# A change to a kernel

A Trainium2 kernel in Tile for eight cores. Each change is traced through the code before it is run; then its result is given, and at the end why.

## The inputs

From the reference program:

~~~python
D_MODEL = 1024
BATCH = 1
SEQ = 512
DEPTH = 1
N_GROUPS_A = 8
GROUP_DIM_A = 64
WIDTH_A = N_GROUPS_A * GROUP_DIM_A
CHUNK = 128
N_HEADS_B = 8
HEAD_DIM_B = 64
WIDTH_B = N_HEADS_B * HEAD_DIM_B
MOBA_BLOCK = 256
MOBA_TOPK = 3
Q_BLOCK = 64
ROPE_THETA = 10000.0
D_FF = 2816
CONV_WIDTH = 3
DEEPNORM_ALPHA = (2.0 * DEPTH) ** 0.25
DEEPNORM_BETA = (8.0 * DEPTH) ** -0.25
LN_EPS = 1e-5
PROJ_WIDTH = 2 * WIDTH_A + 3 * WIDTH_B + 2 * D_MODEL
kernel_name = "hybrid_sgu_moba_convffn_deepnorm"
_first_inputs = setup_float32
_narrow_inputs = setup_float32
~~~

The reference program's inputs, by name, type and shape, before any split over the cores:

~~~text
x: bfloat16 [1, 512, 1024]
w_in: bfloat16 [1, 1024, 4608]
b_gate: bfloat16 [1, 2048]
sgu_ln_g: bfloat16 [1, 512]
sgu_ln_b: bfloat16 [1, 512]
w_spatial: bfloat16 [1, 8, 128, 128]
b_spatial: bfloat16 [1, 8, 128]
w_branch_a: bfloat16 [1, 512, 1024]
w_branch_b: bfloat16 [1, 512, 1024]
w_out: bfloat16 [1, 1024, 1024]
ln1_g: bfloat16 [1, 1024]
ln1_b: bfloat16 [1, 1024]
w_up: bfloat16 [1, 1024, 5632]
conv_w: bfloat16 [1, 3, 5632]
conv_b: bfloat16 [1, 5632]
w_down: bfloat16 [1, 2816, 1024]
ln2_g: bfloat16 [1, 1024]
ln2_b: bfloat16 [1, 1024]
~~~

## The kernel

This version passes the check below.

~~~python
import numpy as np
import ml_dtypes
from concourse import mybir
import concourse.bass as bass
from concourse.libnrt import CoreAddress, get_dma_mask_from_physical, logical_to_physical_core_id
ALU = mybir.AluOpType
ACTF = mybir.ActivationFunctionType
AX = mybir.AxisListType
BF = mybir.dt.bfloat16
F32 = mybir.dt.float32
G8 = [list(range(8))]
CORES = ("core_a", "core_b", "hbm")
ALPHA = 2.0 ** 0.25
EPS = 1e-5
NEG = -1e30
W_O_FIRST = 2
W_O_ORDER = (0, 2, 4, 6, 1, 3, 5, 7)
DEPTH_Q = 4
def input_shard_spec():
    return {
        "sgu_ln_g": (None, CORES),
        "sgu_ln_b": (None, CORES),
        "w_spatial": (None, CORES, None, None),
        "b_spatial": (None, CORES, None),
        "b_gate": (None, CORES),
        "w_down": (None, None, "hbm"),
        "ln2_g": (None, "hbm"),
        "ln2_b": (None, "hbm"),
    }
def _consts():
    half = 32
    inv = 10000.0 ** (-np.arange(half, dtype=np.float64) / half)
    ang = (np.arange(512, dtype=np.float64)[:, None] * inv[None, :]).reshape(4, 128, 32).transpose(1, 0, 2)
    cos, sin = np.cos(ang), np.sin(ang)
    c1 = np.concatenate([cos.reshape(128, 128), sin.reshape(128, 128)], 1)
    ind = np.zeros((6, 4, 128))
    for v in range(2):
        for h in range(2):
            ind[2 * v + h, v, h * 64:(h + 1) * 64] = 1.0
        ind[4 + v, 2 + v] = 1.0
    return [a.astype(ml_dtypes.bfloat16) for a in (c1, ind.reshape(6, 512))]
def kernel(tc, ins, outs):
    nc = tc.nc
    out = outs[0]
    c1_np, ind_np = _consts()
    c1_d = nc.inline_tensor(c1_np, name="const_one")
    ind_d = nc.inline_tensor(ind_np, name="const_ind")
    with tc.sbuf_pool(name="sb", bufs=1) as sb, tc.psum_pool(name="ps", bufs=1) as pp:
        def T(shape, dt, name):
            return sb.tile(shape, dt, name=name)
        def PS(shape, dt, name, tag="mm"):
            return pp.tile(shape, dt, name=name, tag=tag, bufs={"mm": 4, "tr": 2, "acc": 2}[tag])
        def after(a, b):
            tc.add_manual_dep(a.ins, b.ins.name,
                              mybir.DependencyInfo(mybir.DependencyClass.NoSync, mybir.DependencyReason.DATA), reason="order")
        last = {}
        def seq(eng, ins):
            if eng in last:
                after(ins, last[eng])
            last[eng] = ins
            return ins
        ident_t = T([128, 128], BF, "ident")
        ident = ident_t[:]
        nc.vector.memset(ident, 0.0)
        def select(t, cols, pattern, base, cm, op, fill):
            nc.gpsimd.affine_select(out=t[:, cols], in_=t[:, cols], pattern=pattern, compare_op=op, fill=fill, base=base,
                                    channel_multiplier=cm)
        every = slice(0, 128)
        select(ident_t, every, [[-1, 128]], 0, 1, ALU.not_equal, 1.0)
        xb = T([128, 4, 1024], BF, "xb")
        xin = ins["x"][0].rearrange("(t p) n -> p t n", p=128)
        for t in range(2):
            nc.sync.dma_start(out=xb[:, t, :], in_=xin[:, t, :])
        pid = nc.sync.partition_id()
        pid_v = nc.vector.partition_id()
        pid_g = nc.gpsimd.partition_id()
        dum = T([128, 8], F32, "dum")
        nc.vector.memset(dum[:], 0.0)
        dumo = T([128, 8], F32, "dumo")
        nc.scalar.activation(out=dumo[:], in_=dum[:], func=ACTF.Gelu)
        win = ins["w_in"][0].rearrange("(k p) n -> p k n", p=128)
        w_va = T([128, 8, 128], BF, "w_va")
        nc.sync.dma_start(out=w_va[:, :, 0:64], in_=win[:, :, bass.ds(pid * 64 + 512, 64)])
        nc.sync.dma_start(out=w_va[:, :, 64:128], in_=win[:, :, bass.ds(pid * 64, 64)])
        for t in range(2, 4):
            nc.sync.dma_start(out=xb[:, t, :], in_=xin[:, t, :])
        w_qk = T([128, 8, 128], BF, "w_qk")
        nc.sync.dma_start(out=w_qk[:, :, 0:64], in_=win[:, :, bass.ds(pid * 64 + 1024, 64)])
        nc.sync.dma_start(out=w_qk[:, :, 64:128], in_=win[:, :, bass.ds(pid * 64 + 1536, 64)])
        c1 = T([128, 256], BF, "c1")
        nc.sync.dma_start(out=c1[:], in_=c1_d[:])
        cs = T([128, 8, 2, 32], BF, "cs")
        csf = cs[:].rearrange("p (v t) q f -> p v (t q) f", v=2)
        cosv, sinv = csf[:, 0], csf[:, 1]
        fifo = []
        def bulk(o, i, hold=None):
            d = seq("sp", nc.sync.dma_start(out=o, in_=i))
            if hold is not None:
                tc.add_manual_dep(d.ins, hold.ins.name,
                                  mybir.DependencyInfo(mybir.DependencyClass.Sync, mybir.DependencyReason.DATA),
                                  reason="after the exchange")
            if len(fifo) >= DEPTH_Q:
                tc.add_manual_dep(d.ins, fifo[-DEPTH_Q].ins.name,
                                  mybir.DependencyInfo(mybir.DependencyClass.Sync, mybir.DependencyReason.DATA),
                                  reason="queue depth")
            fifo.append(d)
        rows = T([8, 352], BF, "rows")
        rowa = T([16, 128], BF, "rowa")
        nc.vector.memset(rowa[:], 0.0)
        nc.gpsimd.dma_start(out=rowa[0:2, :], in_=ins["b_gate"][0].rearrange("(g n) -> g n", g=2))
        nc.gpsimd.dma_start(out=rowa[2:3, :], in_=ins["b_spatial"][0])
        w_g = T([128, 8, 256], BF, "w_g")
        for k in range(0, 8, 4):
            bulk(w_g[:, k:k + 4, :], win[:, k:k + 4, bass.ds(pid * 256 + 2560, 256)])
        w_v = T([128, 8, 64], BF, "w_v")
        nc.sync.dma_start(out=w_v[:], in_=win[:, :, bass.ds(pid * 64 + 2048, 64)])
        for i, (o, nm) in enumerate(((0, "conv_w"), (3, "conv_w"), (6, "conv_b"), (7, "conv_b"))):
            off = 0 if i in (0, 2) else 2816
            src = ins["conv_w"][0] if i < 2 else ins["conv_b"]
            n = 3 if i < 2 else 1
            nc.sync.dma_start(out=rows[o:o + n, :], in_=src[0:n, bass.ds(pid * 352 + off, 352)])
        w_a = T([128, 4, 1024], BF, "w_a")
        wav = ins["w_branch_a"][0].rearrange("(k p) n -> p k n", p=128)
        w_b = T([128, 4, 1024], BF, "w_b")
        wbv = ins["w_branch_b"][0].rearrange("(k p) n -> p k n", p=128)
        for k in range(4):
            bulk(w_a[:, k, :], wav[:, k, :])
        for k in range(4):
            bulk(w_b[:, k, :], wbv[:, k, :])
        w_o = T([128, 8, 1024], BF, "w_o")
        wov = ins["w_out"][0].rearrange("(k p) n -> p k n", p=128)
        for k in W_O_ORDER[:W_O_FIRST]:
            bulk(w_o[:, k, :], wov[:, k, :])
        ind = T([6, 512], BF, "ind")
        nc.gpsimd.dma_start(out=ind[:], in_=ind_d[:])
        lnr = T([6, 512], BF, "lnr")
        for v, nm in enumerate(("ln1_g", "ln1_b")):
            nc.gpsimd.dma_start(out=lnr[2 * v:2 * v + 2, :], in_=ins[nm][0].rearrange("(h n) -> h n", h=2))
            nc.gpsimd.dma_start(out=lnr[4 + v:5 + v, :], in_=ins["ln2" + nm[3:]][0:1, :])
        wsp = T([128, 128], BF, "wsp")
        nc.gpsimd.dma_start(out=wsp[:], in_=ins["w_spatial"][0, 0])
        gs = T([128, 64], BF, "gs")
        nc.gpsimd.dma_start(out=gs[:], in_=ins["sgu_ln_g"][0:1, :].to_broadcast([128, 64]))
        bs_ = T([128, 64], BF, "bs_")
        nc.gpsimd.dma_start(out=bs_[:], in_=ins["sgu_ln_b"][0:1, :].to_broadcast([128, 64]))
        st2 = T([128, 8, 12], F32, "st2")
        V = T([128, 4, 65], BF, "V")
        nc.gpsimd.memset(V[:, :, 64:65], 1.0)
        nhalf = T([128, 4], F32, "nhalf")
        nc.gpsimd.memset(nhalf[:], -0.5)
        epsc = T([128, 1], F32, "epsc")
        nc.gpsimd.memset(epsc[:], EPS / ALPHA ** 2)
        fac = T([128, 8], F32, "fac")
        nc.gpsimd.memset(fac[:], 1.0)
        nc.gpsimd.memset(fac[:, 3:6], 1.0 / ALPHA)
        nc.gpsimd.memset(fac[:, 7:8], 1.0 / ALPHA)
        def bcast(name, o, i, kind, pat, sizes=None):
            with tc.collective(replica_groups=G8, shared_outs=[o], sems=1, stream=name) as cc:
                (recv,) = cc.sems
                inc = cc.remote_dma_broadcast_einops(o, i, remote_sem=recv, sizes=sizes, **{kind: pat})
                trig = cc.last_trigger
                cc.wait_inc(recv, inc, acquire=[o])
            return trig
        warm = T([128, 512], BF, "warm")
        nc.vector.memset(warm[:], 0.0)
        ps_wm = PS([128, 512], F32, "ps_wm")
        def fill(n, ps=None):
            for _ in range(n):
                f = nc.tensor.matmul((ps or ps_wm)[:], lhsT=warm[:, 0:128], rhs=warm[:], start=True, stop=True)
            return f
        maskq_t, trilt_t = (T([128, 128], BF, n) for n in ("maskq", "trilt"))
        maskq, trilt = maskq_t[:], trilt_t[:]
        swap = T([128, 128], F32, "swap")
        for t, v in ((maskq_t, 0.0), (trilt_t, 1.0), (swap, 0.0)):
            nc.vector.memset(t[:], v)
        qkT = T([128, 2, 512], BF, "qkT")
        nc.vector.memset(qkT[64:128, :, :], 0.0)
        y_all = T([128, 2, 8, 256], BF, "y_all")
        nc.vector.memset(y_all[:], 0.0)
        def mm(*a, **k):
            return seq("pe", nc.tensor.matmul(*a, **k))
        def tp(*a, **k):
            return seq("pe", nc.tensor.transpose(*a, **k))
        class _V:
            def __getattr__(self, name):
                return lambda *a, **k: seq("dve", getattr(nc.vector, name)(*a, **k))
        dv = _V()
        def fill(n):
            for _ in range(n):
                mm(ps_wm[:], lhsT=warm[:, 0:128], rhs=warm[:], start=True, stop=True)
        fill(6)
        xT = T([128, 8, 512], BF, "xT")
        vu = T([128, 4, 128], BF, "vu")
        st = T([128, 4, 6], F32, "st")
        def x_transposes(t):
            tok = slice(t * 128, t * 128 + 128)
            for kh in range(2):
                ps_x = PS([128, 4, 128], BF, f"ps_x{t}{kh}", "mm" if t & 1 else "tr")
                for k in range(4):
                    kk = kh * 4 + k
                    tp(ps_x[:, k, :], xb[:, t, kk * 128:(kk + 1) * 128], ident)
                if kh == 0:
                    dv.tensor_copy(out=xT[:, kh * 4:kh * 4 + 4, tok], in_=ps_x[:])
                else:
                    seq("act", nc.scalar.copy(out=xT[:, kh * 4:kh * 4 + 4, tok], in_=ps_x[:]))
        def vu_mm(t):
            tok = slice(t * 128, t * 128 + 128)
            ps_vu = PS([128, 128], F32, f"ps_vu{t}", "acc")
            for k in range(8):
                mm(ps_vu[:], lhsT=xT[:, k, tok], rhs=w_va[:, k, :], start=k == 0, stop=k == 7)
            return ps_vu
        def vu_out(t, ps_vu):
            seq("act", nc.scalar.activation(out=vu[:, t, :], in_=ps_vu[:], func=ACTF.Gelu))
            dv.bn_stats(out=st[:, t, :], in_=vu[:, t, 0:64])
        x_transposes(0)
        x_transposes(1)
        fill(3)
        vu_out(0, vu_mm(0))
        vu_out(1, vu_mm(1))
        x_transposes(2)
        fill(1)
        x_transposes(3)
        pv = vu_mm(2)
        vu_out(2, pv)
        vu_out(3, vu_mm(3))
        st_all = T([128, 8, 24], F32, "st_all")
        bcast("agst", st_all[:], st[:].rearrange("p a b -> p (a b)"), "repeat", "R p f -> S p R f")
        select(maskq_t, every, [[-1, 128]], 0, 1, ALU.is_ge, NEG)
        select(trilt_t, every, [[1, 128]], 0, -1, ALU.is_ge, 0.0)
        select(swap, slice(0, 64), [[-1, 64]], -64, 1, ALU.not_equal, 1.0)
        select(swap, slice(64, 128), [[-1, 64]], 0, 1, ALU.not_equal, 1.0)
        xs = T([128, 8, 64], BF, "xs")
        nc.gpsimd.tensor_copy(out=xs[:], in_=xT[:, :, bass.ds(pid_g * 64, 64)])
        nc.scalar.activation(out=dumo[:], in_=vu[:, 3, 0:8], func=ACTF.Exp)
        c1v = c1[:].rearrange("p (a f) -> p a f", f=32)
        dv.tensor_scalar(out=cs[:, :, 0, :], in0=c1v, scalar1=0.125, scalar2=None, op0=ALU.mult)
        dv.tensor_copy(out=cs[:, :, 1, :], in_=c1v)
        qkr = T([128, 4, 2, 64], BF, "qkr")
        ps_qks = []
        ps_ra = PS([128, 16], BF, "ps_ra", "acc")
        for t2 in range(2):
            if t2:
                tp(ps_ra[:], rowa[:], ident[0:16, 0:16])
            ps_qk = PS([128, 2, 128], F32, f"ps_qk{t2}")
            for t in range(2):
                tok = slice((t2 * 2 + t) * 128, (t2 * 2 + t) * 128 + 128)
                for k in range(8):
                    mm(ps_qk[:, t, :], lhsT=xT[:, k, tok], rhs=w_qk[:, k, :], start=k == 0, stop=k == 7)
            ps_qks.append(ps_qk)
        seq("act", nc.scalar.activation(out=dumo[:], in_=vu[:, 3, 0:8], func=ACTF.Exp))
        bgh = T([128, 3], F32, "bgh")
        seq("act", nc.scalar.activation(out=bgh[:, 0:2], in_=ps_ra[:, 0:2], func=ACTF.Copy, scale=0.5))
        seq("act", nc.scalar.copy(out=bgh[:, 2:3], in_=ps_ra[:, 2:3]))
        for t2 in range(2):
            tt = slice(t2 * 2, t2 * 2 + 2)
            tq = slice(t2 * 4, t2 * 4 + 4)
            qv = ps_qks[t2][:].rearrange("p t (q h f) -> p (t q) h f", h=2, f=32)
            rc = T([128, 4, 2, 32], BF, f"rc{t2}")
            rsn = T([128, 4, 2, 32], BF, f"rsn{t2}")
            dv.tensor_mul(out=rc[:], in0=qv, in1=cosv[:, tq, :].unsqueeze(2).to_broadcast([128, 4, 2, 32]))
            dv.tensor_mul(out=rsn[:], in0=qv, in1=sinv[:, tq, :].unsqueeze(2).to_broadcast([128, 4, 2, 32]))
            rc5 = rc[:]
            rs5 = rsn[:]
            o5 = qkr[:, tt, :, :].rearrange("p t q (h f) -> p (t q) h f", h=2)
            dv.tensor_sub(out=o5[:, :, 0, :], in0=rc5[:, :, 0, :], in1=rs5[:, :, 1, :])
            dv.tensor_add(out=o5[:, :, 1, :], in0=rc5[:, :, 1, :], in1=rs5[:, :, 0, :])
        gsend = [T([128, 8, 64], BF, f"gsend{g}") for g in range(2)]
        galls = []
        ps_gs = {}
        def gate_mm(g, ks):
            if g not in ps_gs:
                ps_gs[g] = PS([128, 512], F32, f"ps_g{g}", "acc" if g == 0 else "mm")
            for k in ks:
                m = mm(ps_gs[g][:], lhsT=w_g[:, k, g * 128:(g + 1) * 128], rhs=xT[:, k, :], start=k == 0, stop=k == 7)
            return m
        def gate_tanh(g):
            return nc.scalar.activation(out=gsend[g][:], in_=ps_gs[g][:].rearrange("p (r t) -> p r t", r=8),
                                 func=ACTF.Tanh, bias=bgh[:, g:g + 1], scale=0.5)
        def qk_transposes(t2):
            ps_q = PS([64, 2, 256], BF, f"ps_q{t2}", "tr")
            for t in range(2):
                for q in range(2):
                    tp(ps_q[:, q, t * 128:t * 128 + 128], qkr[:, t2 * 2 + t, q, :], ident)
            return ps_q
        mv = T([128, 4, 2], F32, "mv")
        stv = st_all[:].rearrange("p r (a b) -> p r a b", b=6)
        ve = T([128, 4], F32, "ve")
        rs = T([128, 4], F32, "rs")
        def act(*a, **k):
            return seq("act", nc.scalar.activation(*a, **k))
        for t in range(4):
            dv.bn_aggr(out=mv[:, t, :], in_=stv[:, :, t, :])
        dv.tensor_scalar(out=ve[:], in0=mv[:, :, 1], scalar1=EPS, scalar2=None, op0=ALU.add)
        nc.gpsimd.tensor_tensor(out=rs[:], in0=ve[:], in1=nhalf[:], op=ALU.pow)
        ps_q0 = qk_transposes(0)
        act(out=qkT[0:64, :, 0:256], in_=ps_q0[:], func=ACTF.Copy)
        gate_mm(0, range(2))
        qT, kT = qkT[:, 0, :], qkT[:, 1, :]
        negm = T([128, 4], F32, "negm")
        order = (1, 0, 3, 2)
        ps_ss = {}
        pts, ps_ts, pr = {}, {}, {}
        def scores(i):
            n = 128 * (i + 1)
            ps_s = ps_ss[i] = PS([128, 512], F32, f"ps_s{i}")
            mm(ps_s[:, 0:n], lhsT=qT[:, i * 128:i * 128 + 128], rhs=kT[:, 0:n], start=True, stop=False, skip_group_check=True)
            mm(ps_s[:, n - 128:n], lhsT=ident, rhs=maskq, start=False, stop=True, skip_group_check=True)
            dv.tensor_reduce(out=negm[:, i:i + 1], in_=ps_s[:, 0:n], axis=AX.X, op=ALU.max, negate=True)
        def p_exp(i):
            pr[i] = T([128, i + 1, 128], BF, f"pr{i}")
            act(out=pr[i][:], in_=ps_ss[i][:, 0:(i + 1) * 128].rearrange("p (a k) -> p a k", k=128), func=ACTF.Exp,
                bias=negm[:, i:i + 1])
        def p_tp(i):
            ps_ts[i] = PS([128, i + 1, 128], BF, f"ps_t{i}")
            for jj in range(i + 1):
                tp(ps_ts[i][:, jj, :], pr[i][:, jj, :], ident)
        def p_out(i):
            pts[i] = T([128, i + 1, 128], BF, f"pt{i}")
            if i == 3:
                dv.tensor_copy(out=pts[i][:], in_=ps_ts[i][:])
            else:
                act(out=pts[i][:], in_=ps_ts[i][:], func=ACTF.Copy)
        scores(1)
        scores(0)
        ps_q1 = qk_transposes(1)
        act(out=qkT[0:64, :, 256:512], in_=ps_q1[:], func=ACTF.Copy)
        p_exp(1)
        p_exp(0)
        ps_w = PS([128, 128], BF, "ps_w", "tr")
        tp(ps_w[:], wsp[:], ident)
        WT = T([128, 128], BF, "WT")
        dv.tensor_mul(out=WT[:], in0=ps_w[:], in1=trilt)
        vc = T([128, 4, 64], BF, "vc")
        for t in range(4):
            dv.scalar_tensor_tensor(out=vc[:, t, :], in0=vu[:, t, 0:64], scalar=mv[:, t, 0:1], in1=gs[:], op0=ALU.subtract, op1=ALU.mult)
        gate_mm(0, range(2, 4))
        scores(3)
        scores(2)
        vn = T([128, 4, 64], BF, "vn")
        for t in range(4):
            dv.scalar_tensor_tensor(out=vn[:, t, :], in0=vc[:, t, :], scalar=rs[:, t:t + 1], in1=bs_[:], op0=ALU.mult, op1=ALU.add)
        ps_v = PS([128, 4, 64], F32, "ps_v", "tr")
        def v_mm(ts):
            for t in ts:
                for k in range(8):
                    mm(ps_v[:, t, :], lhsT=xT[:, k, t * 128:t * 128 + 128], rhs=w_v[:, k, :], start=k == 0, stop=k == 7)
        ps_y = PS([128, 4, 65], F32, "ps_y", "acc")
        p_tp(1)
        p_tp(0)
        p_out(1)
        p_exp(3)
        p_exp(2)
        p_out(0)
        v_mm(range(4))
        p_tp(3)
        p_out(3)
        p_tp(2)
        p_out(2)
        dv.tensor_copy(out=V[:, :, 0:64], in_=ps_v[:])
        gate_mm(0, range(4, 6))
        ps_m = PS([128, 4, 64], F32, "ps_m")
        mm(ps_m[:], lhsT=WT[:], rhs=vn[:], start=True, stop=True)
        for i in order:
            for jj in range(i + 1):
                mm(ps_y[:, i, :], lhsT=pts[i][:, jj, :], rhs=V[:, jj, :],
                   start=(jj == 0 and i == order[0]), stop=(jj == i), skip_group_check=True)
        gate_mm(0, range(6, 8))
        gate_tanh(0)
        ya = T([64, 4, 2, 64], BF, "ya")
        for h in range(2):
            hp = slice(h * 64, h * 64 + 64)
            ya_i = dv.scalar_tensor_tensor(out=ya[:, :, h, :], in0=ps_m[hp], scalar=bgh[hp, 2:3], in1=vu[hp, :, 64:128],
                                    op0=ALU.add, op1=ALU.mult)
            if h == 0:
                ya_0 = ya_i
        ya_all = T([64, 8, 64], BF, "ya_all")
        trig_a = bcast("a2aya", ya_all[:], ya[:].rearrange("p a b d -> p (a b) d"), "rearrange", "R p S f -> S p R f")
        rinv = T([128, 4, 1], F32, "rinv")
        rinv_i = dv.reciprocal(out=rinv[:], in_=ps_y[:, :, 64:65])
        yb = T([64, 4, 2, 64], BF, "yb")
        for h in range(2):
            hp = slice(h * 64, h * 64 + 64)
            yb_i = dv.tensor_mul(out=yb[:, :, h, :], in0=ps_y[hp, :, 0:64], in1=rinv[hp].to_broadcast([64, 4, 64]))
        yb_all = T([64, 8, 64], BF, "yb_all")
        trig_b = bcast("a2ayb", yb_all[:], yb[:].rearrange("p a b d -> p (a b) d"), "rearrange", "R p S f -> S p R f")
        def gate_exchange(g):
            gall = T([128, 8, 64], BF, f"gall{g}")
            after(bcast(f"a2ag{g}", gall[:], gsend[g][:], "rearrange", "R p S f -> S p R f"), trig_b)
            galls.append(gall[:].rearrange("p (b r) t -> p b r t", b=2))
        gate_exchange(0)
        yTs = {}
        def branch_transposes(nm, yy):
            ps_yt = PS([128, 4, 64], BF, f"ps_yt{nm}", "tr")
            yv = yy[:].rearrange("p (c e) d -> p c (e d)", c=4)
            for c in range(4):
                tp(ps_yt[:, c, :], yv[:, c, :], ident[0:64, 0:64])
            yTs[nm] = T([128, 4, 64], BF, f"yT{nm}")
            nc.vector.tensor_scalar(out=yTs[nm][:], in0=ps_yt[:], scalar1=0.5 / ALPHA, scalar2=None, op0=ALU.mult)
        g1 = gate_mm(1, range(8))
        tanh1 = gate_tanh(1)
        branch_transposes("a", ya_all)
        branch_transposes("b", yb_all)
        gate_exchange(1)
        for n, k in enumerate(W_O_ORDER[W_O_FIRST:]):
            bulk(w_o[:, k, :], wov[:, k, :], {0: ya_0, 1: yb_i, 3: tanh1}.get(n))
        w_up = T([128, 8, 704], BF, "w_up")
        wupr = ins["w_up"][0].rearrange("(k p) n -> p k n", p=128)
        for k in range(0, 8, 2):
            for g in range(2):
                bulk(w_up[:, k:k + 2, g * 352:(g + 1) * 352], wupr[:, k:k + 2, bass.ds(pid * 352 + 2816 * g, 352)])
        wdr = ins["w_down"][0].rearrange("(r f) n -> r f n", r=8)
        CH = [(0, 128), (128, 128), (256, 64), (320, 32)]
        w_d = [T([128, m // 16, 512], BF, f"w_d{c}") for c, (o, m) in enumerate(CH)]
        pieces = [(c, a) for c, (o, m) in enumerate(CH) for a in range(0, m // 16, 2)]
        def load_w_d(ps, hold=None):
            for n, (c, a) in enumerate(ps):
                o = CH[c][0]
                m = CH[c][1]
                bulk(w_d[c][:, a:a + 2, :].rearrange("p a n -> p (a n)"),
                     wdr[:, o:o + m, :].rearrange("r (p a) n -> r p (a n)", p=16)[:, :, a * 512:a * 512 + 1024],
                     hold if n == 0 else None)
        mg = []
        for par in range(2):
            ms = []
            for g, (nm, w) in enumerate((("a", w_a), ("b", w_b))):
                ps_br = PS([128, 4, 64], F32, f"ps_br{nm}{par}")
                for jj in range(4):
                    jc = (jj * 2 + par) * 128
                    for c in range(4):
                        mm(ps_br[:, jj, :], lhsT=w[:, c, jc:jc + 128], rhs=yTs[nm][:, c, :], start=c == 0, stop=c == 3)
                ms.append(T([128, 4, 64], BF, f"m{nm}{par}"))
                dv.scalar_tensor_tensor(out=ms[g][:], in0=galls[par][:, g], scalar=1.0, in1=ps_br[:], op0=ALU.add, op1=ALU.mult)
            mg.append(T([128, 4, 64], BF, f"mg{par}"))
            dv.tensor_add(out=mg[par][:], in0=ms[0][:], in1=ms[1][:])
        lnp = []
        ps_l = {}
        def ln_params_mm(vs):
            for v in vs:
                ps_l[v] = PS([128, 512], F32, f"ps_l{v}", "tr")
                mm(ps_l[v][:], lhsT=ind[:, v * 128:(v + 1) * 128], rhs=lnr[:], start=True, stop=True)
        def ln_params(vs):
            for v in vs:
                t = T([128, 512], BF, f"lnp{v}")
                seq("act", nc.scalar.copy(out=t[:], in_=ps_l[v][:]))
                lnp.append(t)
        ps_wl = PS([128, 512], F32, "ps_wl")
        def fill1(n, cols=512):
            for _ in range(n):
                mm(ps_wl[:, 0:cols], lhsT=warm[:, 0:128], rhs=warm[:, 0:cols], start=True, stop=True)
        def layer_norm1(pss, g, b, o):
            mu = T([128, 2], F32, "mul1")
            s6 = T([128, 4, 6], F32, "s6l1")
            ps_p = PS([128, 2, 6], F32, "ps_p")
            for h in range(2):
                dv.bn_stats(out=s6[:, h, :], in_=pss[h][:])
                mm(ps_p[:, h, :], lhsT=swap[:], rhs=s6[:, h, :], start=h == 0, stop=h == 1, skip_group_check=True)
            conv_weights_mm()
            fill1(1)
            pg = T([128, 512], F32, "pg1")
            dv.tensor_mul(out=pg[:, 0:256], in0=pss[0][:], in1=g[:, 0:256])
            dv.tensor_copy(out=s6[:, 2:4, :], in_=ps_p[:])
            dv.bn_aggr(out=mu[:], in_=s6[:])
            rstd = T([128, 1], F32, "rstdl1")
            std = T([128, 1], F32, "stdl1")
            act(out=std[:], in_=mu[:, 1:2], func=ACTF.Sqrt, bias=epsc[:])
            t = T([128, 512], F32, "tl1")
            for n, (a, e) in enumerate(((0, 128), (128, 256), (256, 384), (384, 512))):
                c = slice(a, e)
                if n < 2:
                    dv.scalar_tensor_tensor(out=t[:, c], in0=g[:, c], scalar=mu[:, 0:1], in1=pg[:, c], op0=ALU.mult,
                                            op1=ALU.subtract, reverse1=True)
                else:
                    dv.scalar_tensor_tensor(out=t[:, c], in0=pss[1][:, a - 256:e - 256], scalar=mu[:, 0:1], in1=g[:, c],
                                            op0=ALU.subtract, op1=ALU.mult)
                if n == 0:
                    dv.reciprocal(out=rstd[:], in_=std[:])
                dv.scalar_tensor_tensor(out=o[n][:], in0=t[:, c], scalar=rstd[:], in1=b[:, c], op0=ALU.mult, op1=ALU.add)
        def layer_norm2(pss, g, b, o):
            mu = T([128, 2], F32, "mul2")
            s6 = T([128, 2, 6], F32, "s6l2")
            for h in range(2):
                dv.bn_stats(out=s6[:, h, :], in_=pss[h][:])
            bcast("agst2", st2[:], s6[:].rearrange("p h f -> p (h f)"), "repeat", "R p f -> S p R f")
            pg = T([128, 512], F32, "pg")
            t = T([128, 512], F32, "tl2")
            for h in range(2):
                c = slice(h * 256, h * 256 + 256)
                dv.tensor_mul(out=pg[:, c], in0=pss[h][:], in1=g[:, c])
            dv.bn_aggr(out=mu[:], in_=st2[:, bass.ds(pid_v & 6, 2), :].rearrange("p r (h f) -> p r h f", f=6))
            rstd = T([128, 1], F32, "rstdl2")
            std = T([128, 1], F32, "stdl2")
            act(out=std[:], in_=mu[:, 1:2], func=ACTF.Sqrt, bias=epsc[:])
            for h in range(2):
                c = slice(h * 256, h * 256 + 256)
                dv.scalar_tensor_tensor(out=t[:, c], in0=g[:, c], scalar=mu[:, 0:1], in1=pg[:, c], op0=ALU.mult, op1=ALU.subtract,
                                        reverse1=True)
                if h == 0:
                    dv.reciprocal(out=rstd[:], in_=std[:])
                dv.scalar_tensor_tensor(out=o[h][:], in0=t[:, c], scalar=rstd[:], in1=b[:, c], op0=ALU.mult, op1=ALU.add)
        PARTS = [[(0, 0, 0, 128)], [(1, 0, 0, 128)], [(0, 128, 0, 128)], [(1, 128, 0, 128)],
                 [(0, 256, 0, 64), (1, 256, 64, 64)],
                 [(0, 320, 0, 32), (1, 320, 32, 32), (0, 320, 64, 32), (1, 320, 96, 32)]]
        cwa = T([128, 6, 8], F32, "cwa")
        cw, ps_cs = [], []
        def conv_weights_mm():
            ps_cs.append(PS([128, 6, 8], BF, "ps_c"))
            for c, parts in enumerate(PARTS):
                for g, o, p, m in parts:
                    tp(ps_cs[0][p:p + m, c, :], rows[:, o:o + m], ident[0:8, 0:8])
        def conv_weights():
            dv.tensor_mul(out=cwa[:], in0=ps_cs[0][:], in1=fac[:].unsqueeze(1).to_broadcast([128, 6, 8]))
            for c, parts in enumerate(PARTS):
                g = 1 if c in (1, 3) else 0
                for gg, o, p, m in parts:
                    if gg != g:
                        nc.gpsimd.tensor_copy(out=cwa[p:p + m, c, 0:3], in_=cwa[p:p + m, c, 3:6])
                        nc.gpsimd.tensor_copy(out=cwa[p:p + m, c, 6:7], in_=cwa[p:p + m, c, 7:8])
                cw.append([cwa[:, c, i:i + 1] for i in ((3, 4, 5, 7) if g else (0, 1, 2, 6))])
        act(out=dumo[:], in_=yTs["a"][:, 0, 0:8], func=ACTF.Sqrt, scale=0.0, bias=epsc[:])
        ps_mix = [PS([128, 256], F32, f"ps_mix{q}", "acc") for q in range(2)]
        ln_params_mm((0, 1))
        ln_params((0, 1))
        ln_params_mm((2, 3))
        ln_params((2, 3))
        for k in range(8):
            h, q, j = k // 4, (k // 2) % 2, k % 2
            mm(ps_mix[q][h * 64:(h + 1) * 64, j * 128:j * 128 + 128], lhsT=xs[:, k, :], rhs=ident,
               start=j == 0, stop=False, skip_group_check=True)
        for q, ks in ((0, W_O_ORDER[:4]), (1, W_O_ORDER[:4]), (0, W_O_ORDER[4:7]), (1, W_O_ORDER[4:7]), (0, W_O_ORDER[7:]), (1, W_O_ORDER[7:])):
            for k in ks:
                for h in range(2):
                    mm(ps_mix[q][h * 64:(h + 1) * 64, :], lhsT=mg[k % 2][:, k // 2, :],
                       rhs=w_o[:, k, h * 512 + q * 256:h * 512 + q * 256 + 256],
                       start=False, stop=k == 7, skip_group_check=True)
        x1 = [T([128, 128], BF, f"x1{n}") for n in range(4)]
        x1Tv = {}
        trig_x = []
        def x1_send(h):
            for jj in range(2):
                ps_xt = PS([128, 128], BF, f"ps_xt{h}{jj}", "tr")
                tp(ps_xt[:], x1[2 * h + jj][:], ident)
                x1s = T([128, 128], BF, f"x1s{h}{jj}")
                act(out=x1s[:], in_=ps_xt[:], func=ACTF.Copy)
                x1T = T([128, 8, 128], BF, f"x1T{h}{jj}")
                trig_x.append(bcast(f"agx1{h}{jj}", x1T[:], x1s[:], "repeat", "R p f -> S p R f"))
                x1Tv[h, jj] = x1T[:].rearrange("p r (h t) -> p r h t", h=2)
        layer_norm1(ps_mix, lnp[0], lnp[1], x1)
        for h in range(2):
            x1_send(h)
            fill1(2 - h)
        fill1(1, 384)
        conv_weights()
        x1d = T([128, 2, 2, 2, 64], BF, "x1d")
        for a in range(2):
            for jj in range(2):
                nc.sync.dma_start(out=x1d[:, a, jj], in_=x1Tv[a, jj][:, bass.ds(pid & 6, 2), bass.ds(pid & 1, 1), :])
        load_w_d(pieces, trig_x[3])
        act(out=dumo[:], in_=lnp[3][:, 0:8], func=ACTF.Gelu)
        KS = [[(a, j, h, h * 4 + a * 2 + j) for j in range(2) for h in range(2)] for a in range(2)]
        def up_mm(ps, lo, m, a, dst, toks=None):
            for j, h, k in [(j, h, k) for (_, j, h, k) in KS[a]]:
                rhs = x1Tv[a, j][:, :, h, :] if toks is None else toks(a, j, h)
                mm(dst(ps), lhsT=w_up[:, k, lo:lo + m], rhs=rhs, start=(toks is None and a == 0 and (j, h) == (0, 0)),
                   stop=(a == 1 and (j, h) == (1, 1)), skip_group_check=True)
        def conv(ps, n, off, w, m, nm, dt):
            ct = T([128, n], F32, "ct" + nm)
            fin = ct if dt == F32 else T([128, n], dt, "cf" + nm)
            nc.scalar.activation(out=ct[:], in_=ps[:, off:off + n], func=ACTF.Identity, bias=w[3], scale=w[2])
            e = 0 if off else 1
            dv.scalar_tensor_tensor(out=ct[:, e:n], in0=ps[:, off + e - 1:off + n - 1], scalar=w[1], in1=ct[:, e:n], op0=ALU.mult, op1=ALU.add)
            e = 0 if off else 2
            if e and fin is not ct:
                nc.gpsimd.tensor_copy(out=fin[:, 0:2], in_=ct[:, 0:2])
            dv.scalar_tensor_tensor(out=fin[:, e:n], in0=ps[:, off + e - 2:off + n - 2], scalar=w[0], in1=ct[:, e:n], op0=ALU.mult, op1=ALU.add)
            return fin
        hid_all = []
        def twice(o, x, y, n):
            m = o.shape[0]
            x, y = (v.rearrange("p (i t) -> p i t", i=n).unsqueeze(2).to_broadcast([m, n, 2, 128]) for v in (x, y))
            dv.tensor_mul(out=o.rearrange("p (i h) t -> p i h t", h=2), in0=x, in1=y)
        def send(c, hd, m):
            ha = T([128, m // 16, 128], BF, f"ha{c}")
            bcast(f"a2ah{c}", ha[:], hd, "rearrange", "R (p a) S f -> S (R p) a f", {"p": 16})
            hid_all.append(ha)
        ps_f = [PS([128, 256], F32, f"ps_f{q}", "acc") for q in range(2)]
        def down(c, q=None):
            if c == 0:
                for a in range(2):
                    for jj in range(2):
                        for t in range(2):
                            mm(ps_f[a][t * 64:t * 64 + 64, jj * 128:jj * 128 + 128], lhsT=x1d[:, a, jj, t, :], rhs=ident,
                               start=jj == 0, stop=False, skip_group_check=True)
            n = CH[c][1] // 16
            for a in range(n):
                for qq in (range(2) if q is None else [q]):
                    mm(ps_f[qq][:], lhsT=hid_all[c][:, a, :], rhs=w_d[c][:, a, qq * 256:qq * 256 + 256],
                       start=False, stop=(c == 3 and a == n - 1), skip_group_check=True)
        for c in range(2):
            ps_u = [PS([128, 512], F32, f"ps_u{c}{g}") for g in range(2)]
            if c == 0:
                for g, a, j in ((0, 0, 0), (0, 0, 1), (1, 0, 0), (0, 1, 0), (0, 1, 1), (1, 0, 1), (1, 1, 0), (1, 1, 1)):
                    for h in range(2):
                        mm(ps_u[g][:], lhsT=w_up[:, h * 4 + a * 2 + j, g * 352:g * 352 + 128], rhs=x1Tv[a, j][:, :, h, :],
                           start=(a, j, h) == (0, 0, 0), stop=(a, j, h) == (1, 1, 1), skip_group_check=True)
            else:
                for g in range(2):
                    for a in range(2):
                        up_mm(ps_u[g], g * 352 + 128, 128, a, lambda p: p[:])
            ca = conv(ps_u[0], 512, 0, cw[2 * c], 128, f"a{c}", F32)
            cg = conv(ps_u[1], 512, 0, cw[2 * c + 1], 128, f"g{c}", BF)
            ga = T([128, 512], BF, f"ga{c}")
            nc.scalar.activation(out=ga[:], in_=ca[:], func=ACTF.Gelu)
            hd = T([128, 8, 128], BF, f"hd{c}")
            twice(hd[:], ga[:], cg[:], 4)
            send(c, hd[:], 128)
        ps_u4 = PS([128, 512], F32, "ps_u4")
        for a in range(2):
            for (_, j, h, k) in KS[a]:
                for g in range(2):
                    mm(ps_u4[g * 64:(g + 1) * 64, :], lhsT=w_up[:, k, g * 352 + 256:g * 352 + 320], rhs=x1Tv[a, j][:, :, h, :],
                       start=(a, j, h) == (0, 0, 0), stop=(a, j, h) == (1, 1, 1), skip_group_check=True)
        c4 = conv(ps_u4, 512, 0, cw[4], 128, "x4", BF)
        ga4 = T([128, 512], BF, "ga4")
        nc.scalar.activation(out=ga4[64:128, :], in_=c4[0:64, :], func=ACTF.Gelu)
        ps_u5 = PS([128, 258], F32, "ps_u5")
        mm(ps_u5[:], lhsT=warm[:, 0:128], rhs=warm[:, 0:258], start=True, stop=False, skip_group_check=True)
        for a in range(2):
            for (_, j, h, k) in KS[a]:
                for t in range(2):
                    for g in range(2):
                        p0 = t * 64 + g * 32
                        lw = w_up[:, k, g * 352 + 320:g * 352 + 352]
                        stop = (a, j, h) == (1, 1, 1)
                        mm(ps_u5[p0:p0 + 32, 2:258], lhsT=lw, rhs=x1Tv[a, j][:, t * 4:t * 4 + 4, h, :], start=False, stop=stop,
                           skip_group_check=True, tile_position=(0, p0))
                        if t == 1:
                            mm(ps_u5[p0:p0 + 32, 0:2], lhsT=lw, rhs=x1Tv[a, j][:, 3, h, 62:64], start=False, stop=stop,
                               skip_group_check=True, tile_position=(0, p0))
        down(0)
        c5 = conv(ps_u5, 256, 2, cw[5], 128, "x5", BF)
        hd4 = T([64, 8, 128], BF, "hd4")
        twice(hd4[:], ga4[64:128, :], c4[64:128, :], 4)
        send(2, hd4[:], 64)
        ga5 = T([128, 256], BF, "ga5")
        hd5 = T([32, 8, 128], BF, "hd5")
        for t in range(2):
            p0 = t * 64
            nc.scalar.activation(out=ga5[p0 + 32:p0 + 64, :], in_=c5[p0:p0 + 32, :], func=ACTF.Gelu)
            twice(hd5[:, t * 4:t * 4 + 4, :], ga5[p0 + 32:p0 + 64, :], c5[p0 + 32:p0 + 64, :], 2)
        send(3, hd5[:], 32)
        down(1)
        for q in range(2):
            down(2, q)
            down(3, q)
        yo = [T([128, 256], BF, f"yo{h}") for h in range(2)]
        layer_norm2(ps_f, lnp[2], lnp[3], yo)
        ov = out[0].rearrange("(i p) (h n) -> p i h n", i=4, h=2)
        with tc.collective(replica_groups=G8, shared_outs=[y_all[:]], sems=4, stream="gather") as cc:
            for arm in tc.SwitchCoreId([mybir.EngineType.Pool], n=512):
                me = arm.logical
                r = me % 8
                phys = [logical_to_physical_core_id(me - r + i, arm.node_id_4) for i in range(8)]
                root = CoreAddress.from_physical(phys[0])
                def engines(i):
                    return get_dma_mask_from_physical(phys[i], phys[0])
                if r:
                    for q in range(2):
                        cc.remote_dma(y_all[:, q, r, :], yo[q][:], remote_sem=cc.sems[2 * q + r // 4], pid=root.pnc,
                                      routing_id=root.rid, dma_engine_mask=engines(r))
                else:
                    cc.wait_entry_barrier(synchronizes=[])
                    for q in range(2):
                        for g in range(2):
                            rs_ = range(max(4 * g, 1), 4 * g + 4)
                            cnt = sum(bin(engines(i)).count("1") for i in rs_)
                            cc.wait_inc(cc.sems[2 * q + g], cnt, acquire=[y_all[:, q, rs_[0]:rs_[-1] + 1, :]])
        for q in range(2):
            nc.sync.dma_start(out=ov[:, 0, 0, q * 256:q * 256 + 256], in_=yo[q][:])
        for q in range(2):
            yv = y_all[:, q].rearrange("p (i h) n -> p h i n", h=2)
            for h, i0, i1 in ((1, 0, 2), (1, 2, 4), (0, 1, 4)):
                nc.sync.dma_start(out=ov[:, i0:i1, h, q * 256:q * 256 + 256], in_=yv[:, h, i0:i1])
~~~

## The check

Each version is built for the chip and then run in the instruction-level simulator with its race detector on. The run must end, and the outputs must be finite and agree with the reference within bounds. A version can fail by a data race, a semaphore race, a deadlock, NaN or inf, wrong values, a read of memory that it has not written, or a refusal by the build. The simulator fills memory that was never written with NaN and refuses most reads of bytes that still belong to an earlier tile. Tile gives a tile its slot at its first write; tiles of one tag take their slots in the order in which the code first writes them, while other ready work may be reordered; a deadlock over slots is found when the kernel is built.

## Change 1, to the kernel above

~~~diff
--- before.py
+++ after.py
@@ -436,7 +436,7 @@
         ps_l = {}
         def ln_params_mm(vs):
             for v in vs:
-                ps_l[v] = PS([128, 512], F32, f"ps_l{v}", "tr")
+                ps_l[v] = PS([128, 512], F32, f"ps_l{v}", "tr" if v < 2 else "mm")
                 mm(ps_l[v][:], lhsT=ind[:, v * 128:(v + 1) * 128], rhs=lnr[:], start=True, stop=True)
         def ln_params(vs):
             for v in vs:
@@ -454,10 +454,9 @@
             for h in range(2):
                 dv.bn_stats(out=s6[:, h, :], in_=pss[h][:])
                 mm(ps_p[:, h, :], lhsT=swap[:], rhs=s6[:, h, :], start=h == 0, stop=h == 1, skip_group_check=True)
+            ln_params_mm((2, 3))
             conv_weights_mm()
             fill1(1)
-            pg = T([128, 512], F32, "pg1")
-            dv.tensor_mul(out=pg[:, 0:256], in0=pss[0][:], in1=g[:, 0:256])
             dv.tensor_copy(out=s6[:, 2:4, :], in_=ps_p[:])
             dv.bn_aggr(out=mu[:], in_=s6[:])
             rstd = T([128, 1], F32, "rstdl1")
@@ -466,12 +465,8 @@
             t = T([128, 512], F32, "tl1")
             for n, (a, e) in enumerate(((0, 128), (128, 256), (256, 384), (384, 512))):
                 c = slice(a, e)
-                if n < 2:
-                    dv.scalar_tensor_tensor(out=t[:, c], in0=g[:, c], scalar=mu[:, 0:1], in1=pg[:, c], op0=ALU.mult,
-                                            op1=ALU.subtract, reverse1=True)
-                else:
-                    dv.scalar_tensor_tensor(out=t[:, c], in0=pss[1][:, a - 256:e - 256], scalar=mu[:, 0:1], in1=g[:, c],
-                                            op0=ALU.subtract, op1=ALU.mult)
+                dv.scalar_tensor_tensor(out=t[:, c], in0=pss[n // 2][:, a % 256:a % 256 + 128], scalar=mu[:, 0:1], in1=g[:, c],
+                                        op0=ALU.subtract, op1=ALU.mult)
                 if n == 0:
                     dv.reciprocal(out=rstd[:], in_=std[:])
                 dv.scalar_tensor_tensor(out=o[n][:], in0=t[:, c], scalar=rstd[:], in1=b[:, c], op0=ALU.mult, op1=ALU.add)
@@ -518,10 +513,6 @@
                 cw.append([cwa[:, c, i:i + 1] for i in ((3, 4, 5, 7) if g else (0, 1, 2, 6))])
         act(out=dumo[:], in_=yTs["a"][:, 0, 0:8], func=ACTF.Sqrt, scale=0.0, bias=epsc[:])
         ps_mix = [PS([128, 256], F32, f"ps_mix{q}", "acc") for q in range(2)]
-        ln_params_mm((0, 1))
-        ln_params((0, 1))
-        ln_params_mm((2, 3))
-        ln_params((2, 3))
         for k in range(8):
             h, q, j = k // 4, (k // 2) % 2, k % 2
             mm(ps_mix[q][h * 64:(h + 1) * 64, j * 128:j * 128 + 128], lhsT=xs[:, k, :], rhs=ident,
@@ -544,6 +535,8 @@
                 x1T = T([128, 8, 128], BF, f"x1T{h}{jj}")
                 trig_x.append(bcast(f"agx1{h}{jj}", x1T[:], x1s[:], "repeat", "R p f -> S p R f"))
                 x1Tv[h, jj] = x1T[:].rearrange("p r (h t) -> p r h t", h=2)
+        ln_params_mm((0, 1))
+        ln_params((0, 1))
         layer_norm1(ps_mix, lnp[0], lnp[1], x1)
         for h in range(2):
             x1_send(h)
@@ -554,6 +547,7 @@
         for a in range(2):
             for jj in range(2):
                 nc.sync.dma_start(out=x1d[:, a, jj], in_=x1Tv[a, jj][:, bass.ds(pid & 6, 2), bass.ds(pid & 1, 1), :])
+        ln_params((2, 3))
         load_w_d(pieces, trig_x[3])
         act(out=dumo[:], in_=lnp[3][:, 0:8], func=ACTF.Gelu)
         KS = [[(a, j, h, h * 4 + a * 2 + j) for j in range(2) for h in range(2)] for a in range(2)]
~~~

### Trace

1. The hunks, in order.
 - `ln_params_mm`: `ps_l2` and `ps_l3` move from tag "tr" (2 slots) to "mm" (4 slots).
 - `layer_norm1`, top: `ln_params_mm((2, 3))` goes in after the two `ps_p` matmuls and before `conv_weights_mm()`; the tile `pg1` and its multiply go.
 - `layer_norm1`, loop: one formula, indexed `pss[n // 2][:, a % 256:a % 256 + 128]`.
 - Before the `ps_mix` matmuls: the four parameter calls go.
 - Before the call of `layer_norm1`: `ln_params_mm((0, 1))` and `ln_params((0, 1))` come in.
 - After the `x1d` loads: `ln_params((2, 3))` comes in.

2. Names and list positions. `lnp` is filled by append, so position matters. The first `ln_params((0, 1))` gives `lnp[0]`, `lnp[1]`, and the call `layer_norm1(ps_mix, lnp[0], lnp[1], x1)` follows it. `ln_params((2, 3))` appends positions 2 and 3. The first reader is `act(out=dumo[:], in_=lnp[3][:, 0:8], func=ACTF.Gelu)`, two lines later; then `layer_norm2(ps_f, lnp[2], lnp[3], yo)`. `ps_l[2]` and `ps_l[3]` enter the dict inside `layer_norm1`, before `ln_params((2, 3))` reads them. `ln_params_mm` is defined above `layer_norm1`, and `conv_weights_mm` before the call. No name is read early.

3. Tag "tr". Last holders before the change point are `ps_yta` and `ps_ytb`, read by the `yTs` `tensor_scalar` operations. Then `ps_l0`, `ps_l1` take the two slots and are freed by two ScalarE copies. Then `ps_xt00`, `ps_xt01`, `ps_xt10`, `ps_xt11` follow. `ps_xt00` needs `ps_l0` freed; its copy precedes the `Sqrt` in the "act" chain and depends only on its own matmul. That chain goes forward only.

4. Tag "mm", run by hand. The four slots hold `ps_bra0`, `ps_brb0`, `ps_bra1`, `ps_brb1`; each is freed by its `scalar_tensor_tensor` into `ms`, and the `mg` sums must exist before the mix matmuls finish. New first writes, in code order: `ps_p`, `ps_l2`, `ps_l3`, `ps_c`, `ps_wl`. `ps_wl` is created earlier, but its first write is in `fill1(1)`. So the first four fill all four slots, and `ps_wl` is a fifth. Formerly only three of the five were in this tag. Does the fifth close a cycle?

5. The wait of `ps_wl`. `ps_l2` and `ps_l3` are freed only by `ln_params((2, 3))`, after both sends, and `ps_c` only by `conv_weights()`, also later. PE has its order fixed by `seq("pe", ...)`, so the transposes of `x1_send` stand behind `fill1(1)`. If `ps_wl` had to take the slot of `ps_l2` or `ps_l3`, PE would stop: the copies of `ps_l2` and `ps_l3` stand in the "act" chain behind the `x1s` copies, which need those transposes. The fourth slot is that of `ps_p`. Its only reader is `dv.tensor_copy(out=s6[:, 2:4, :], in_=ps_p[:])`, later in the code than `fill1(1)`. Its predecessors in the "dve" chain are the two `bn_stats`; with the `pg` multiply removed nothing else stands between. Its data comes from two matmuls ahead of `fill1(1)` on PE. It does not depend on `fill1(1)` or on any "mm" tile. Ready work may be placed ahead of a first write that waits for a slot, so the copy runs, `ps_p` is released and `ps_wl` takes its bank. This closes, at the cost of a PE stall.

6. Later "mm" users. `fill1(2)`, `fill1(1)` and `fill1(1, 384)` reuse `ps_wl`, no new slot. No other "mm" tile is first written until `ps_u00`. By then: `ps_wl` ends with `fill1(1, 384)`; `ps_c` ends with the `cwa` multiply; `ps_l2` and `ps_l3` end with their copies. The copies follow the four `x1s` copies on ScalarE, whose transposes are already ahead on PE. `ps_u00` and `ps_u01` take two freed slots, `ps_u10` and `ps_u11` the others. None of the releases waits for an up-projection matmul, so the path is acyclic.

7. Arithmetic of the loop. Old trips 0 and 1 computed `pg - g*mu` through `reverse1=True`, with `pg = p*g`; new trips compute `(p - mu)*g`, the same quantity. Slices: n=0 gives `pss[0]` columns 0:128; n=1 (a=128) gives `pss[0]` 128:256; n=2 (a=256) gives `pss[1]` 0:128; n=3 (a=384) gives `pss[1]` 128:256. `g[:, c]` covers 0:128 up to 384:512 to match, and all four `t[:, c]` are written before the next line reads them. `rstd` is written in trip 0 before use.

8. Legality. The Trainium skill's PSUM page allows a VectorE instruction at most one tensor input from PSUM: here `in0` is PSUM, `in1` is SBUF bf16, and `mu` is a pointer scalar. Trips 2 and 3 already had this form. `ps_l2`, `ps_l3` are 512 fp32 = 2,048 bytes, exactly one bank. SBUF loses `pg1`, 2,048 bytes per partition.

9. PSUM bits and banks. `ps_l2` and `ps_l3` use `start=True, stop=True` in banks of their own. The skill says a `first_mm` clears only its own bank and quadrants, so the open or finished groups of `ps_p` and `ps_mix` are untouched; `ps_p` has also had its `stop=h == 1` before. Does `ps_wl` overwrite `ps_p` before the copy has read it? The slot release depends on all accessors, the `tensor_copy` included, so the matmul waits for it. Two live tiles do not share a bank, so ScalarE copying `ps_l2` collides with no other engine.

10. Removed early block. Its matmuls gave only a place in the PE order; `ps_mix` is now first written right after the branch matmuls. Its inputs `xs`, `mg`, `w_o` carry their own dependencies, and "acc" order is unchanged: `ps_mix0`, `ps_mix1`, then `ps_f`. `ind` and `lnr` are written once by earlier loads and not altered after, so the later reads find the same bytes. Broadcasts keep their order and semaphores; `load_w_d(pieces, trig_x[3])` keeps its hold.

11. Weighing. The riskiest new place is `ps_wl` as fifth tile of a four-slot tag. It is closed by `dv.tensor_copy(out=s6[:, 2:4, :], in_=ps_p[:])`, which depends on nothing behind `fill1(1)`. No fault was found in values, reads or operands. The forecast is that the version passes.

Verdict before the run: it passes the check (chance of passing: 90 in 100).

### Result

The version passed the check.

## Why change 1 passed

A near version deadlocked:

~~~text
concourse.bass_interp.DeadlockException: Deadlock detected!
Tile ps_xt00_763 (needed by I-764, InstMatmult from kernel.py::183) is waiting for a slot of tag 'tr' of pool 'ps' (bufs=2); all of that tag's slots are held by ps_l2_732, ps_l3_734.
If the tiles on a line above must be live at the same time, raise bufs= for their tag or give some of them another tag.
Core 0, ins I-766, InstActivation from kernel.py::290 deadlocked waiting for instruction I-764, InstMatmult from kernel.py::183 to complete in instruction I-766
[cut]
~~~

From that version to this one:

~~~diff
--- before.py
+++ after.py
@@ -437,5 +437,5 @@
         def ln_params_mm(vs):
             for v in vs:
-                ps_l[v] = PS([128, 512], F32, f"ps_l{v}", "tr")
+                ps_l[v] = PS([128, 512], F32, f"ps_l{v}", "tr" if v < 2 else "mm")
                 mm(ps_l[v][:], lhsT=ind[:, v * 128:(v + 1) * 128], rhs=lnr[:], start=True, stop=True)
         def ln_params(vs):
~~~

The hardest place was the PSUM tags. The two moved matmuls for `ps_l2` and `ps_l3` run inside `layer_norm1`, but their only readers, the copies of `ln_params((2, 3))`, stand behind the four `x1s` copies in the "act" chain. Both tiles are therefore live through all of `x1_send`.

The line that keeps this right is `"tr" if v < 2 else "mm"`. It leaves the two "tr" slots, freed by the copies of `ps_l0` and `ps_l1`, to the `ps_xt` tiles.

The near version had plain `"tr"`. Its message says that `ps_xt00_763` waits for a slot while `ps_l2_732` and `ps_l3_734` hold both, and that activation I-766 (likely the first `x1s` copy) waits for matmul I-764. Those slots come free only behind that activation, so the cycle closes. Tile found it while building, so nothing reached a chip.

The cost moves to "mm": `ps_p`, `ps_l2`, `ps_l3`, `ps_c` fill four slots and `ps_wl` is fifth. `dv.tensor_copy(out=s6[:, 2:4, :], in_=ps_p[:])` frees one, because nothing it needs lies behind `fill1(1)`. The deciding rule, that a tile's first write waits for a slot of its tag, comes from the message and from the rules given under the check.

The trace in hindsight. Step 5 decided it: it found that `ps_wl` takes the slot of `ps_p`, and that this slot is released without help from any later PE work. Step 3 left `ps_l2` and `ps_l3` out of "tr", which is the placement the near version lacked. One clause of step 5 is too wide: the copy does depend on "mm" tiles, since it reads `ps_p` and, through `bn_stats` and the mix matmuls, needs the `ps_br` tiles. What holds, and is enough, is that it needs no tile that waits for a slot at or behind `ps_wl`. The pass settles, for the build and the simulator, the doubts in steps 4 to 6 about a fifth "mm" tile. Timing, including the PE stall named in step 5, is not run.

To carry over. When matmuls into PSUM tiles are moved ahead of other work but their readers stay behind it, list every tile of the same tag first written in between. Check that some slot is released by an instruction that does not itself wait for one of those tiles.
